# A change to a kernel

A Trainium2 kernel in raw Bass. Each change is traced through the code before it is run; then its result is given, and at the end why.

## The inputs

From the reference program:

~~~python
D_MODEL = 1024
BATCH = 1
SEQ = 512
DEPTH = 1
CHUNK = 64
MIX_WIDTH = D_MODEL
LRU_WIDTH = MIX_WIDTH // 2
ATT_WIDTH = MIX_WIDTH - LRU_WIDTH
LRU_BLOCKS = 8
LRU_BLOCK_W = LRU_WIDTH // LRU_BLOCKS
CONV_W = 4
LRU_C = 8.0
ATT_HEADS = 8
ATT_HEAD_DIM = ATT_WIDTH // ATT_HEADS
Q_BLOCK = 128
D_FF = -(-8 * D_MODEL // (3 * 256)) * 256
IN_COLS = 2 * LRU_WIDTH + 3 * ATT_WIDTH
EPS = 1e-6
CONV_WIDTH = D_MODEL // 2
CONV_GROUPS = 8
CONV_K = 3
ATTN_HEADS = 8
HEAD_DIM = 64
ATTN_WIDTH = ATTN_HEADS * HEAD_DIM
N_BRANCH = 2
FFN_HIDDEN = 2816
FFN_CONV_K = 3
IN_SPLITS = (CONV_WIDTH, CONV_WIDTH, CONV_WIDTH, ATTN_WIDTH, ATTN_WIDTH, ATTN_WIDTH, ATTN_HEADS, N_BRANCH * D_MODEL)
IN_WIDTH = sum(IN_SPLITS)
_drawn_inputs = setup_inputs
def setup_inputs(seed=0):
    out = dict(first_inputs(seed))
    for name, value in second_inputs(seed + 1).items():
        if name != "x":
            out[name + "_2"] = value
    return out
def setup_inputs(seed=0):
    import zlib
    import numpy as np
    out = dict(_drawn_inputs(seed))
    spreads = {}
    factors = {'b_rg': 8.0,
     'b_ig': 8.0,
     'norm_mix_g_2': 2.859,
     'b_gate_2': 8.0,
     'norm_ffn_g_2': 12.461,
     'norm_f_g_2': 7.704}
    for name, (base, spread) in spreads.items():
        noise = np.random.default_rng([zlib.crc32(name.encode()), seed]).standard_normal(out[name].shape)
        drawn = base * np.exp(spread * noise) if base else spread * noise
        out[name] = __import__('jax').numpy.asarray(drawn.astype(out[name].dtype))
    for name, factor in factors.items():
        out[name] = (out[name] * factor).astype(out[name].dtype)
    return out
~~~

## The kernel

This version passes the check below. Parts that the changes do not touch are left out, as marked.

~~~python
from contextlib import ExitStack
import concourse.bass as bass
from concourse import mybir
F32 = mybir.dt.float32
F32R = mybir.dt.float32r
BF16 = mybir.dt.bfloat16
ALU = mybir.AluOpType
ACT = mybir.ActivationFunctionType
P = 128
TOKENS = 512
D = 1024
DC = D // P
TB = TOKENS // P
WIDTH = 512
# ... lines 15 to 19 left out
EPS = 1e-6
# ... lines 21 to 26 left out
CAUSAL = sum(TOKENS - P * b for b in range(TB))
HALF = TOKENS // 2
KH = FC // 2
KEY_AT = [512, 128, 1024, 0]
QUERY_AT = [896, 1024, 512, 0]
# ... lines 32 to 45 left out
SLABS = []
HOME = []
def _add(w, kind, k0, nk, c0, nc_, home=None):
    SLABS.append((w, kind, k0, nk, c0, nc_))
    HOME.append(home or ("raw", sum(h[0] == "raw" for h in HOME), 0))
    return len(SLABS) - 1
def _cols_a(w, c0, n):
    first = len(SLABS)
    for j in range(n // COLS_A):
        _add(w, "A", 0, DC, c0 + j * COLS_A, COLS_A)
    return first
SUBS = [(0, 4), (4, 4), (8, 3)]
PRODUCTS = [("x", 0, (0, 0), (0, 0)),
            ("x", 1, (0, 1), (0, 1)),
            ("raw", 0, (1, 0), (1, 0)),
            ("x", 2, (1, 1), (0, 0)),
            ("y", 0, (1, 1), (1, 0)),
            ("y", 1, (0, 1), (0, 1)),
            ("x", 3, (1, 0), (1, 1))]
N_PARTS = len(PRODUCTS) * len(SUBS)
PRODUCT_BANK = [4, 6, 4, 0, 6, 2, 0]
MIX2_ORDER = [4, 5, 6, 7, 0, 1, 2, 3]
def _seven(w):
    first = len(SLABS)
    for place, stage, (kh, nh), _ in PRODUCTS:
        for j, (k0, nk) in enumerate(SUBS):
            _add(w, "B", kh * KH + k0, nk, nh * WIDTH, WIDTH, (place, j, stage) if place != "raw" else None)
    return first
S_LX = _cols_a("w_in", 0, WIDTH)
# ... lines 75 to 110 left out
S_DOWN = _seven("w_ffn_out")
# ... lines 112 to 125 left out
MIX_COLS = [WIDTH, 2 * WIDTH, 0, F_AT + HEADS, F_AT + HEADS + WIDTH, F_AT + HEADS + D, F_AT + HEADS + D + WIDTH]
# ... lines 127 to 142 left out
S_O2 = _cols_a("w_o_2", 0, D)
# ... lines 144 to 171 left out
S_DOWN2 = _seven("w_down_2")
N_SLABS = len(SLABS)
# ... lines 174 to 267 left out
def two_blocks(nc, t, out):
    with ExitStack() as ctx:
        def sb(name, shape, dt=F32, where=None):
            return (where or ctx).enter_context(nc.sbuf_tensor(name, shape, dt))
        def sem(name):
            return ctx.enter_context(nc.semaphore(name))
# ... lines 274 to 291 left out
        small = sb("small", [P, 64])
# ... lines 293 to 382 left out
        xnat = sb("xnat", [P, TB, D], F32, act_scope)
        act_scope.close()
        gain_out = nc.alloc_sbuf_tensor_at("gain_out", [P, D], F32, offset=x_base + 4 * 3 * WIDTH)
        junk = nc.alloc_sbuf_tensor_at("junk", [P, WIDTH], F32, offset=x_base + 4 * 3 * WIDTH + 4 * D)
        f_rows = nc.dram_tensor("f_rows", (HEADS, TOKENS), F32, kind="Internal").ap()
        psum = ctx.enter_context(nc.psum_tensor("psum", [P, 8, TOKENS], F32))
        x_in = [sem(f"x_in{b}") for b in range(TB)]
# ... lines 390 to 410 left out
        slab_done = sem("slab_done")
# ... lines 412 to 436 left out
        product_kept, rest_begun, half_done = sem("product_kept"), sem("rest_begun"), sem("half_done")
        xn_sq, xn_mean = sem("xn_sq"), sem("xn_mean")
# ... lines 439 to 443 left out
        f_stored, negf_in = sem("f_stored"), sem("negf_in")
        gate_pre, gate_ready = sem("gate_pre"), sem("gate_ready")
        s_done, s_max, p_exp, p_ready2, pt_done, pt_ready = sem("s_done"), sem("s_max"), sem("p_exp"), sem("p_ready2"), sem("pt_done"), sem("pt_ready")
        pv2_done = sem("pv2_done")
        up_scaled, up_tap, up_conv, up_silu = sem("up_scaled"), sem("up_tap"), sem("up_conv"), sem("up_silu")
# ... lines 449 to 455 stand in the diff
        def tap_col(tap, chunk):
            return par[:, bass.ds(chunk + (NROWS + tap * 2 * FC), 1)]
        z_sems = {"xz_in": xz_in, "xz_added": xz_added, "rz_in": rz_in, "yz_in": yz_in, "yz_added": yz_added, "second_in": second_in}
        def mix_chain(i):
            place = v2[:, 0:2] if i % 3 == 0 else v2[:, 2:4] if i % 3 == 1 else gc[:, 0:2] if i == 2 else rstd[:, 0:2]
# ... lines 461 to 469 left out
        def xg2_block(kh, th):
            return xg2[:, kh * WC:(kh + 1) * WC, th * HALF:(th + 1) * HALF]
        def home(s, n):
# ... lines 473 to 488 left out
            if s >= S_DOWN2 and (place, at) == ("y", 2):
                return y_last[:, 0:n]
            return (x_buf if place == "x" else y_buf)[at][:, 0:n]
        def landed(s, step=0):
# ... lines 493 to 498 left out
            second = s >= S_DOWN2
# ... lines 500 to 504 left out
        def quarter(n):
            kh, th = PRODUCTS[n // 3][3]
            k0, nk = SUBS[n % 3]
            return hid[:, kh * KH + k0:kh * KH + k0 + nk, th * HALF:(th + 1) * HALF]
        def xg_block(kh, th):
            return xg[:, kh * WC:(kh + 1) * WC, th * HALF:(th + 1) * HALF]
        def part_view(x, n):
            k0, nk = SUBS[n % 3]
            return x[:, k0 * HALF:(k0 + nk) * HALF].rearrange("p (k n) -> p k n", k=nk)
        def down_count(s):
            if S_DOWN <= s < S_K2:
                return s - S_DOWN + 1
            return s - S_DOWN2 + 1 + N_PARTS if s >= S_DOWN2 else 0
# ... lines 518 to 524 left out
        def act_block(x, kh, th):
            return x[:, kh * WC:(kh + 1) * WC, th * HALF:(th + 1) * HALF]
# ... lines 527 to 529 left out
        def hid_block(i, th):
            return hid[:, 2 * i:2 * i + 2, th * HALF:(th + 1) * HALF]
# ... lines 532 to 535 left out
        def _(sp):
            def load_slab(s, i=None):
                w, kind, k0, nk, c0, nc_ = SLABS[s]
# ... lines 539 to 544 left out
                dst = home(s, nk * nc_).rearrange("p (k n) -> p k n", k=nk)
                sp.dma_start(dst, src).then_inc(landed(s)[0], 16)
# ... lines 547 to 654 left out
            for s in range(S_DOWN2, N_SLABS):
# ... lines 656 to 658 left out
                if s == S_DOWN2:
                    sp.wait_ge(w_lo_ready, second_at("p6", LAST - 2) + 1)
                    sp.wait_ge(slab_done, second_at("p3", LAST - 1) + 1)
                if s == S_DOWN2 + 6:
                    sp.wait_ge(w_lo_ready, S_DOWN2)
                if s == S_DOWN2 + 12:
                    sp.wait_ge(slab_done, S_DOWN2)
                if s == S_DOWN2 + 14:
                    sp.wait_ge(xn_turned, 2)
# ... lines 668 to 678 stand in the diff
            g.memset(ident[:], 0.0).then_inc(ident_zeroed, 1)
            pool.wait_ge(ident_zeroed, 1)
            g.affine_select(out=ident[:], in_=ident[:], compare_op=ALU.not_equal, fill=1.0, base=0,
                            pattern=[[-1, P]], channel_multiplier=1).then_inc(ident_set, 1)
            g.memset(ones[:], 1.0).then_inc(const_set, 1)
            g.memset(eps[:, 0:1], EPS).then_inc(const_set, 1)
            g.memset(eps[:, 1:2], EPS * EPS).then_inc(const_set, 1)
# ... lines 686 to 701 left out
            def add_block(s):
                w, _, k0, nk, c0, nc_ = SLABS[s]
                place, at, stage = HOME[s]
                if stage:
                    used = (S_DOWN2 if s >= S_DOWN2 else S_DOWN) + 3 * [p[:2] for p in PRODUCTS].index((place, stage - 1)) + at
                    pool.wait_ge(w_lo_half, down_count(used))
                    pool.wait_ge(w_lo_ready, used + 1)
                    src = t[w][0].rearrange("(k p) n -> p k n", p=P)[:, k0:k0 + nk, c0:c0 + nc_]
                    g.dma_start(home(s, nk * nc_).rearrange("p (k n) -> p k n", k=nk), src,
                                accum_op=ALU.add).then_inc(landed(s)[0], 16)
            n = 0
            for rs in ((N_MIX,), (N_LRU,), (N_ATT,), (N_FFN,), (N_FINAL, N_MIX2)):
                if rs[0] == N_FINAL:
                    for kind, i in UP_ORDER:
                        if kind in NEXT_OF:
                            pool.wait_ge(w_lo_ready, up_at(kind, i) + 1)
                            s = up_at(NEXT_OF[kind], i)
                            w, _, k0, nk, c0, nc_ = SLABS[s]
                            src = t[w][0].rearrange("(k p) n -> p k n", p=P)[:, k0:k0 + nk, c0:c0 + nc_]
                            g.dma_start(home(s, nk * nc_).rearrange("p (k n) -> p k n", k=nk), src,
# ... lines 722 to 738 left out
                if rs[0] == N_FINAL:
                    for kind, i in MIX_ORDER:
                        if kind in NEXT_OF:
                            pool.wait_ge(w_lo_ready, mix_at(kind, i) + 1)
                            s = mix_at(NEXT_OF[kind], i)
                            w, _, k0, nk, c0, nc_ = SLABS[s]
                            src = t[w][0].rearrange("(k p) n -> p k n", p=P)[:, k0:k0 + nk, c0:c0 + nc_]
                            g.dma_start(home(s, nk * nc_).rearrange("p (k n) -> p k n", k=nk), src,
# ... lines 747 to 783 left out
            for kind, i in SECOND_UP_ORDER:
                if kind in NEXT_OF:
                    pool.wait_ge(w_lo_ready, second_at(kind, i) + 1)
                    s = second_at(NEXT_OF[kind], i)
                    w, _, k0, nk, c0, nc_ = SLABS[s]
# ... lines 789 to 794 left out
        def _(act):
# ... lines 796 to 809 left out
            def square(src, scale=1.0):
# ... lines 811 to 813 left out
                A(sq[:, n % 2], src, ACT.Square, scale=scale).then_inc(sq_ready, 1)
                state["sq"] += 1
            def split_act(q, hi, src, gain, free=None):
# ... lines 817 to 819 left out
                A(hi, src, ACT.Copy, scale=gain).then_inc(act_hi_ready, 1)
            def root(r, src):
                act.wait_ge(ssq_done, r + 1)
                A(rstd[:, RSTD_AT[r]], src, ACT.Sqrt, bias=eps[:, 0:1],
                  scale=1.0 / (WIDTH if r in (N_LRU, N_ATT) else D)).then_inc(root_done, 1)
# ... lines 825 to 837 left out
            A(small[:, 0:4], par[:, AT["lru_lambda"]:AT["lru_lambda"] + WC], ACT.Abs).then_inc(lam_abs, 1)
            act.wait_ge(lam_abs, 1)
            A(small[:, 4:8], small[:, 0:4], ACT.Exp, scale=-1.0).then_inc(lam_exp, 1)
            for s in range(0, S_V + 1):
# ... lines 842 to 848 left out
                if 2 <= s < 2 + WC:
# ... lines 850 to 854 left out
                    A(gate_t[:, c % 2], psum[:, b + 2], ACT.Sigmoid, bias=col("b_rg", c)).then_inc(act_step, 1)
                    A(gate_i[:, c % 2], psum[:, b + 3], ACT.Sigmoid, bias=col("b_ig", c)).then_inc(gate_read, 1)
# ... lines 857 to 859 left out
                    A(gate_t[:, c % 2], gate_t[:, c % 2], ACT.Tanh, scale=decay[:, c:c + 1]).then_inc(tanh_done, 1)
                    act.wait_ge(tanh_done, c + 1)
                    A(root_t[:, c % 2], gate_t[:, c % 2], ACT.Sqrt).then_inc(root_t_done, 1)
# ... lines 863 to 866 left out
            def log_part(h):
# ... lines 868 to 872 left out
                A(z, z, ACT.Exp, scale=-1.0).then_inc(act_step, 1)
                act.wait_ge(act_step, WC + h + 1)
                A(z, z, ACT.Ln, bias=1.0).then_inc(z_log, 1)
# ... lines 876 to 918 left out
            for c in range(DC):
                A(xg[:, c], xT[:, c], ACT.Copy, scale=col("norm_ffn", c)).then_inc(xg_ready, 1)
            act.wait_ge(rstd_ready, TURN[N_FFN] + 1)
            for th in range(2):
                for m in range(2):
                    A(rstd[:, 1 + th, m * HALF:(m + 1) * HALF], rstd[:, 0, th * HALF:(th + 1) * HALF], ACT.Copy).then_inc(r_doubled, 1)
# ... lines 925 to 927 left out
            def split_part(n, s_down=S_DOWN):
# ... lines 929 to 933 left out
                if made is not None:
                    act.wait_ge(sum_made, made + n % 3 + 1 + (12 if s_down == S_DOWN2 else 0))
# ... lines 936 to 1005 left out
            for c in range(DC):
                A(xg2[:, c], xT[:, c], ACT.Copy, scale=gain_both[:, c:c + 1]).then_inc(xg_ready, 1)
# ... lines 1008 to 1011 left out
            A(rstd[:, RSTD_AT[N_MIX2]], rstd[:, RSTD_AT[N_MIX2]], ACT.Sqrt, bias=eps[:, 1:2], scale=1.0 / D).then_inc(root_done, 1)
# ... lines 1013 to 1024 left out
            def sigmoids(i, nh):
                n = 2 * (i - FIRST_GATE) + 1 - nh
                act.wait_ge(gate_pre, n + 1)
                for j in range(2):
                    m = 2 * n + j
                    A((gc if m < DC else ga)[:, m % DC], mix_result(i, nh)[:, j], ACT.Sigmoid,
                      bias=col("b_gate_2", m)).then_inc(gate_ready, 1)
# ... lines 1032 to 1037 left out
            A(fsum[:, 1], fsum[:, 1], ACT.Exp, scale=-1.0).then_inc(f_exp, 1)
            act.wait_ge(f_exp, 1)
            A(fsum[:, 1], fsum[:, 1], ACT.Ln, bias=1.0).then_inc(f_ln, 1)
# ... lines 1041 to 1046 left out
            for e in range(S_MIX, S_V2):
# ... lines 1048 to 1052 left out
                if (kind, i) == ("p0", FIRST_GATE):
                    act.wait_ge(pair_made, 2)
                    for c in range(WC):
                        A(conv_u[:, c], conv_p[:, c], ACT.Copy, scale=col("conv_mix_w_2", 2 * WC + c)).then_inc(first_tap, 1)
# ... lines 1057 to 1066 left out
            def exps(h):
                for n, i in enumerate(QUERY_ORDER):
                    act.wait_ge(s_max, TB * h + n + 1)
                    part = probs[:, h % 2, QUERY_AT[i]:QUERY_AT[i] + P * (i + 1)]
                    k = 4 * (h % 2) + i
                    A(part, part, ACT.Exp, bias=small[:, 16 + k:17 + k], scale=-1.0, accum_out=small[:, 32 + k:33 + k]).then_inc(p_exp, 1)
# ... lines 1073 to 1075 left out
            for h in range(HEADS):
# ... lines 1077 to 1081 left out
                if h == 6:
                    act.wait_ge(s_max, 3 * TB)
# ... lines 1084 to 1108 left out
            def first_taps(i, side):
                own, to = (0, 2) if side == 0 else (4, 0)
                for j in range(2):
                    act.wait_ge(up_scaled, 4 * i + 2 * side + j + 1)
                    A(tmp[:, to + j], tmp[:, own + j], ACT.Copy, scale=tap_col(2, 2 * i + side * FC + j)).then_inc(up_tap, 1)
# ... lines 1114 to 1120 left out
            def quarter_hi(q):
                if q == 0:
                    act.wait_ge(xg_ready, 3 * DC)
                    act.wait_ge(half_done, 2)
# ... lines 1125 to 1128 left out
            def keep_second(kind, i):
# ... lines 1130 to 1138 left out
                if kind == "p2":
                    act.wait_ge(*((z_rest, n - 1) if i > SECOND_SEVEN else (sums_lo_ready, 12)))
                    A(ups(i)[:, :, 0:HALF], pair(psum[:, UP_BANK["p2"]]), ACT.Copy).then_inc(z_n0, 1)
            def gate_taps(i):
# ... lines 1143 to 1146 left out
                for j in range(2):
                    A(gate_conv[:, j], gates[:, j], ACT.Copy, scale=tap_col(2, 2 * i + j)).then_inc(up_tap, 1)
            def up_taps(i):
                act.wait_ge(z_n1, PAIRS + i - SECOND_SEVEN + 1)
                act.wait_ge(up_conv, 4 * i)
                for j in range(2):
                    A(hid[:, 2 * i + j], ups(i)[:, j], ACT.Copy, scale=tap_col(2, FC + 2 * i + j)).then_inc(up_tap, 1)
# ... lines 1154 to 1182 left out
            for e in range(S_UP + 2 * SECOND_SEVEN + 1, S_DOWN2):
# ... lines 1184 to 1192 left out
                if (kind, i) == ("up1", LAST):
                    act.wait_ge(slab_done, e + 1)
                    act.wait_ge(up_conv, 4 * (LAST - 1) + 2)
                    for j in range(2):
                        A(gates[:, j], psum[:, LAST_CONV_BANKS[j]], ACT.Copy, scale=tap_col(2, FC + 2 * LAST + j)).then_inc(last_scaled, 1)
# ... lines 1198 to 1209 left out
                if (kind, i) == ("gate1", LAST):
                    act.wait_ge(slab_done, e + 1)
                    for j in range(2):
                        A(hid[:, 2 * LAST + j], psum[:, LAST_GATE_BANKS[j]], ACT.Copy, scale=tap_col(2, 2 * LAST + j)).then_inc(last_scaled, 1)
# ... lines 1214 to 1217 left out
                if (kind, i) == ("p5", LAST - 1):
                    act.wait_ge(slab_done, e + 1)
                    act.wait_ge(up_hidden, 12)
                    for n in range(3):
                        split_part(n, S_DOWN2)
            nc.scalar.preload_act_table(ACT.Sqrt)
            def square_rows(u):
                b, half = UNITS[u]
                act.wait_ge(xn_sum, u + 1)
                if u:
# ... lines 1228 to 1233 stand in the diff
            def scale_row(b):
                half = b // 2
                act.wait_ge(xn_gained, b + 1)
                act.wait_ge(xn_inverse, b + 1)
                part = xnat[:, b, half * WIDTH:(half + 1) * WIDTH]
                A(part, part, ACT.Copy, scale=small[:, 52 + b:53 + b]).then_inc(xn_scaled, 1)
            for n in range(N_PARTS - 1):
                split_w(S_DOWN2 + n + 2)
                split_part(n + 3, S_DOWN2)
                if n in (2, 5):
                    act.wait_ge(up_hidden, 2 * LAST)
                    act.wait_ge(ffn_hidden, 2 * FFN_STEPS + 2)
                    act.wait_ge(slab_done, S_DOWN2 + n + 1)
                    keep_product(PRODUCT_BANK[n // 3], tmp[:, 2 * (n // 3):2 * (n // 3) + 2])
                if n in (1, 4):
                    k = (n - 1) // 3
                    act.wait_ge(xn_turned, k + 1)
                    A(xnat[:, 2 * k:2 * k + 2].rearrange("p b d -> p (b d)"),
                      psum[:, 0:4].rearrange("p b n -> p (b n)"), ACT.Copy).then_inc(xn_ready, 1)
                if n in (9, 15, 18):
                    for u in {9: (0, 1), 15: (2, 3), 18: (4, 5)}[n]:
                        square_rows(u)
                if n == 16:
                    row_root(0)
# ... lines 1258 to 1269 stand in the diff
            steps = {"n": 0, "evicted": 0, "mid": 4 * SECOND_SEVEN}
            def mark(ins):
                steps["n"] += 1
                ins.then_inc(dve_step, 1)
            def settle():
# ... lines 1275 to 1281 left out
            def split_w(s, i=None):
                if s >= N_SLABS:
# ... lines 1284 to 1301 left out
            def finished(s, i=None):
                dve.wait_ge(slab_done, s + 1 + (0 if i is None else 2 * i))
# ... lines 1304 to 1322 left out
            def decay_rate():
                dve.wait_ge(par_ready, 2)
                mark(V.tensor_tensor(gain_both[:, :], par[:, AT["norm_final"]:AT["norm_final"] + DC],
# ... lines 1326 to 1328 left out
                mark(V.tensor_scalar(small[:, 8:12], small[:, 4:8], 2.0, None, ALU.add))
                settle()
                mark(V.reciprocal(small[:, 8:12], small[:, 8:12]))
                settle()
                mark(V.tensor_tensor(small[:, 12:16], small[:, 8:12], small[:, 4:8], ALU.mult))
                settle()
                mark(V.tensor_tensor(small[:, 16:20], small[:, 12:16], small[:, 12:16], ALU.mult))
                settle()
                mark(V.tensor_scalar(small[:, 20:24], small[:, 16:20], 1.0 / 19, None, ALU.mult))
                for k in range(17, 1, -2):
                    settle()
                    mark(V.scalar_tensor_tensor(small[:, 20:24], small[:, 20:24], 1.0 / k, small[:, 16:20], ALU.add, ALU.mult))
                settle()
                mark(V.scalar_tensor_tensor(small[:, 20:24], small[:, 20:24], 1.0, small[:, 12:16], ALU.add, ALU.mult))
                mark(V.tensor_scalar(small[:, 24:28], lam, 0.0, -4.0, ALU.min, ALU.mult))
                settle()
                V.scalar_tensor_tensor(decay[:, :], small[:, 20:24], 8.0, small[:, 24:28], ALU.mult, ALU.add).then_inc(decay_ready, 1)
            def conv(c):
                mark(V.tensor_scalar(xc[:, c], lx[:, c], col("conv_w", 3 * WC + c), col("conv_b", c), ALU.mult, ALU.add))
                for d in range(1, 4):
# ... lines 1349 to 1351 left out
                    if d < 3:
                        mark(ins)
# ... lines 1354 to 1400 left out
            V.tensor_copy(small[:, 32:32 + TB], psum[:, 7, 0:TB]).then_inc(row_read, 1)
# ... lines 1402 to 1423 left out
            for b in (2, 3):
                V.tensor_scalar(v[:, b], bank(S_V + 1, b), small[:, 32 + b:33 + b], None, ALU.mult).then_inc(v_read, 1)
# ... lines 1426 to 1493 left out
            def split_part(n, second=0):
                if n >= N_PARTS:
                    return
                dve.wait_ge(part_hi_ready, n + 1 + N_PARTS * second)
# ... lines 1498 to 1602 left out
            def block_of(kh, th, j):
                k0, nk = SUBS[j]
                return hid[:, kh * KH + k0:kh * KH + k0 + nk, th * HALF:(th + 1) * HALF]
            def make_sum(n, second=0):
# ... lines 1607 to 1610 left out
                dst, one, two = ((k0b, k0b, k1b), (k0a, k0a, k0b), (k1a, k1a, k0a), (k0b, k1b, k0a))[n // 3]
                V.tensor_tensor(dst, one, two, ALU.subtract).then_inc(sum_made, 1)
# ... lines 1613 to 1619 left out
            for n in range(N_PARTS - 1):
# ... lines 1621 to 1637 left out
                if n == 17:
# ... lines 1639 to 1642 left out
                    for m in range(WC):
                        V.tensor_tensor(xT[:, WC + m, HALF:], xT[:, WC + m, HALF:], rest[:, m], ALU.add).then_inc(src_ready, 1)
# ... lines 1645 to 1650 left out
            for m in range(WC):
                pos = WC + m
                if m == 0:
                    dve.wait_ge(half_done, 1)
                if m == 2:
                    finished(S_K2 - 1)
                V.tensor_tensor(xT[:, m, HALF:], psum[:, PRODUCT_BANK[6] + m // 2, m % 2 * HALF:(m % 2 + 1) * HALF],
                                xT[:, m, HALF:], ALU.add).then_inc(src_ready, 1)
# ... lines 1659 to 1710 left out
            V.tensor_copy(small[:, 52:52 + TB], psum[:, bank_of(GROUP[S_K2]) + 3, 0:TB]).then_inc(row_read, 1)
# ... lines 1712 to 1731 left out
            def recombine_mix(kind, i):
# ... lines 1733 to 1741 left out
                if kind == "p2":
                    if i == 0:
                        dve.wait_ge(sums_lo_ready, 8)
                    V.tensor_tensor(b[:, :, 0:HALF], pair(psum[:, UP_BANK["p2"]]), row_factor(0), ALU.mult).then_inc(z_n0, 1)
                if kind == "p3":
# ... lines 1747 to 1751 left out
                    V.tensor_tensor(a[:, :, 0:HALF], pair(psum[:, UP_BANK["p4"]]), pair(rest), ALU.add).then_inc(z_m0, 1)
                    dve.wait_ge(z_m0, n)
                    scaled(a[:, :, 0:HALF], 0)
                if kind == "p5":
# ... lines 1756 to 1758 left out
                    V.tensor_tensor(a[:, :, HALF:], pair(rest), pair(k1), ALU.add).then_inc(z_m1, 1)
                    dve.wait_ge(z_m1, n)
                    scaled(a[:, :, HALF:], 1)
                if kind == "p6":
                    bank6 = OUT_BANKS[0] if i == MIXES - 1 else UP_BANK["p6"]
                    V.tensor_tensor(b[:, :, HALF:], pair(psum[:, bank6]), pair(rest), ALU.subtract).then_inc(z_n1, 1)
                    dve.wait_ge(z_n1, n)
                    scaled(b[:, :, HALF:], 1)
            def out_product(n):
                dve.wait_ge(gate_ready, 2 * (n + 1))
                for j in range(2):
                    ins = V.tensor_tensor(gc[:, 2 * n + j], psum[:, OUT_BANKS[j]], gc[:, 2 * n + j], ALU.mult)
                    ins.then_inc(early_read, 1) if j else mark(ins)
# ... lines 1772 to 1814 left out
            def largest(h):
# ... lines 1816 to 1820 left out
                for n, i in enumerate(QUERY_ORDER):
                    dve.wait_ge(s_done, 3 * h + (1, 2, 2, 3)[n])
                    w = P * (i + 1)
                    V.tensor_tensor_reduce(out=probs[:, h % 2, QUERY_AT[i]:QUERY_AT[i] + w],
                                           in0=head_columns(h)[:, QUERY_AT[i]:QUERY_AT[i] + w], in1=neg_f[:, h, 0:w],
                                           scale=-1.0, scalar=3.0e38, op0=ALU.add, op1=ALU.min,
                                           accum_out=small[:, at + i:at + i + 1]).then_inc(s_max, 1)
            def normalise(h):
                at = 32 + 4 * (h % 2)
                for n, i in enumerate(QUERY_ORDER):
                    dve.wait_ge(p_exp, TB * h + n + 1)
                    mark(V.reciprocal(small[:, at + 8 + i:at + 9 + i], small[:, at + i:at + i + 1]))
                    settle()
                    part = probs[:, h % 2, QUERY_AT[i]:QUERY_AT[i] + P * (i + 1)]
                    V.tensor_scalar(part, part, small[:, at + 8 + i:at + 9 + i], None, ALU.mult).then_inc(p_ready2, 1)
# ... lines 1836 to 1839 left out
            for b in (2, 3):
                V.tensor_scalar(v2[:, b], bank(S_V2 + 1, b), small[:, 52 + b:53 + b], None, ALU.mult).then_inc(v_read, 1)
# ... lines 1842 to 1948 left out
            def recombine_second(kind, i):
                n = PAIRS + i - SECOND_SEVEN + 1
                if kind == "p3":
# ... lines 1952 to 1957 left out
                    V.tensor_tensor(gates[:, :, 0:HALF], pair(psum[:, UP_BANK["p4"]]), pair(rest_2), ALU.add).then_inc(z_m0, 1)
                if kind == "p5":
# ... lines 1960 to 1962 left out
                    V.tensor_tensor(gates[:, :, HALF:], pair(rest_2), pair(kept_1), ALU.add).then_inc(z_m1, 1)
                if kind == "p6":
                    b = LAST_GATE_BANKS[0] if i == LAST - 1 else UP_BANK["p6"]
                    V.tensor_tensor(ups(i)[:, :, HALF:], pair(psum[:, b]), pair(rest_2), ALU.subtract).then_inc(z_n1, 1)
# ... lines 1967 to 2003 left out
            for e in range(S_UP + 2 * SECOND_SEVEN + 1, S_DOWN2):
                kind, i = SECOND_UP_ORDER[e - S_UP]
                finished(e)
# ... lines 2007 to 2039 left out
            split_w(S_DOWN2 + 2)
# ... lines 2041 to 2047 left out
            def rows_product(p):
                b = PRODUCT_BANK[p]
                return psum[:, b:b + 2]
            rest, p1, p5 = tmp[:, 4:6], tmp[:, 0:2], tmp[:, 2:4]
            xr = [[xnat[:, 2 * th:2 * th + 2, nh * WIDTH:(nh + 1) * WIDTH] for nh in range(2)] for th in range(2)]
            def gain_early(b):
                half, u = b // 2, (0, 1, 4, 5)[b]
                dve.wait_ge(xn_sq, u + 1)
# ... lines 2056 to 2068 stand in the diff
                                       ALU.mult, ALU.mult).then_inc(xn_out, 1)
            for n in range(N_PARTS - 1):
                if n < 12:
                    make_sum(n, 1)
                finished(S_DOWN2 + n)
                if n:
                    split_w(S_DOWN2 + n + 2)
                split_part(n + 3, 1)
                if n == 8:
                    dve.wait_ge(xn_ready, 1)
                    V.tensor_tensor(xr[0][0], rows_product(2), xr[0][0], ALU.add).then_inc(xn_sum, 2)
                if n == 11:
                    dve.wait_ge(product_kept, 4)
                    V.tensor_tensor(rest, rows_product(3), p1, ALU.subtract).then_inc(rest_begun, 1)
                    dve.wait_ge(rest_begun, 2)
                    dve.wait_ge(xn_ready, 2)
                    mark(V.tensor_tensor(xr[1][1], xr[1][1], p5, ALU.add))
                    settle()
                    mark(V.tensor_tensor(xr[0][1], xr[0][1], rest, ALU.add))
                    dve.wait_ge(gain_in, 16)
                    gain_early(0)
                    gain_early(1)
                if n == 14:
                    settle()
                    V.tensor_tensor(xr[0][1], rows_product(4), xr[0][1], ALU.add).then_inc(xn_sum, 2)
                if n == 16:
                    row_mean(0)
                    row_mean(1)
                if n == 17:
                    mark(V.tensor_tensor(rest, rows_product(5), rest, ALU.add))
                    settle()
# ... lines 2100 to 2122 stand in the diff
            sems = {"evicted": evicted, "lg_ready": lg_ready, "ffn_gate": ffn_gate, "ffn_up": ffn_up,
                    "gate_pre": gate_pre, "src_ready": src_ready, "up_scaled": up_scaled}
            def wait_freed(g, more=0):
                name, count = freed(g)
                pe.wait_ge(sems[name], count + more)
# ... lines 2128 to 2136 left out
            def product(dst, stationary, moving, first, last, after_one=None, after_two=None):
                ins = mm(dst, stationary[0], moving[0], start=first, stop=False)
                if after_one:
                    after_one(ins)
                ins = mm(dst, stationary[0], moving[1], start=False, stop=False)
                if after_two:
                    after_two(ins)
                return mm(dst, stationary[1], moving[0], start=False, stop=last)
            def w_part(s, k, c0, n):
                at = k * SLABS[s][5] + c0
                return w_at(w_hi, s, at, n), w_at(w_lo, s, at, n)
            def act_part(chunk, t0=0, n=TOKENS):
                return act_hi[:, chunk, t0:t0 + n], act_lo[:, chunk, t0:t0 + n]
            def slab_a(s, q=None, part=act_part, order=range(DC), ahead=lambda pos: None, bank=None, half=None):
                wait_w(s)
                b = bank_of(GROUP[s]) if bank is None else bank
                for pos, k in enumerate(order):
# ... lines 2154 to 2156 left out
                    for j in range(SLABS[s][5] // P):
                        ins = product(psum[:, b + j], w_part(s, k, j * P, P), part(k), pos == 0, pos == DC - 1)
# ... lines 2159 to 2161 left out
            def slab_b(s, part, q=None, order=(0, 1, 2, 3), ahead=lambda m: None):
# ... lines 2163 to 2167 left out
                for m in order:
                    ahead(m)
                    for k in range(WC):
                        ins = product(psum[:, b + m], w_part(s, k, m * P, P), part(k), k == 0, k == WC - 1)
                ins.then_inc(slab_done, 1)
            def slab_v(s, part, before=lambda k: None, first=range(TB), ahead=lambda tb: None):
                wait_w(s)
                if part == 0:
                    wait_banks(GROUP[s])
                b = bank_of(GROUP[s])
                for k in range(ROWS_B):
                    before(k)
                    for tb in first if k == 0 else range(TB):
                        if k == 0:
                            ahead(tb)
                        ins = product(psum[:, b + tb], act_part(ROWS_B * part + k, tb * P, P), w_part(s, k, 0, WIDTH),
                                      part == 0 and k == 0, part == 1 and k == ROWS_B - 1)
# ... lines 2185 to 2190 left out
            def turn_row(row, bank):
                for tb in range(TB):
# ... lines 2193 to 2200 left out
            for tb in range(TB):
                pe.wait_ge(x_in[tb], 16)
                for c in range(DC):
# ... lines 2204 to 2206 left out
                    if tb == TB - 1:
# ... lines 2208 to 2245 left out
            def scores_kq(h):
# ... lines 2247 to 2249 left out
                for kb in (1, 3, 0, 2):
# ... lines 2251 to 2253 left out
                    dst = columns(h, KEY_AT[kb], n)
# ... lines 2255 to 2258 left out
            def suffix(h):
                pairs = [(kb, jb) for kb in (0, 1, 3, 2) for jb in range(kb, TB)]
                def part(kb, jb, source, kind):
# ... lines 2262 to 2350 left out
            def seven_up(s, kind, bank, sums=(s_hi, s_lo)):
                for k in range(WC):
# ... lines 2353 to 2357 left out
                    for m in range(2):
                        dst = psum[:, bank, m * HALF:(m + 1) * HALF]
                        wh, wl = w_part(s, k, m * P, P)
# ... lines 2361 to 2421 left out
            def seven_product(n, k, m):
                at, k0 = PRODUCT_BANK[n // 3], SUBS[n % 3][0]
                dst = psum[:, at + m // 2, m % 2 * HALF:(m % 2 + 1) * HALF]
                fresh = n % 3 == 0 and n // 3 not in (2, 4) and k == 0 and m % 2 == 0
                hi, lo = (x[:, (k0 + k) * HALF:(k0 + k + 1) * HALF] for x in (part_hi, part_lo))
                wh, wl = w_part(S_DOWN + n, k, m * P, P)
# ... lines 2428 to 2433 left out
            for n in range(N_PARTS):
# ... lines 2435 to 2446 left out
                nk = SUBS[n % 3][1]
# ... lines 2448 to 2453 left out
                else:
                    wait_w(S_DOWN + n)
                    for m in range(4):
                        for k in range(nk):
                            ins = seven_product(n, k, m)
                        if m == 1:
                            ins.then_inc(half_done, 1)
# ... lines 2461 to 2522 left out
            def scores_qk(h):
# ... lines 2524 to 2527 left out
                for i in QUERY_ORDER:
# ... lines 2529 to 2531 left out
                    dst = columns(h, QUERY_AT[i], n)
                    mm(dst, queries[:, i * P:(i + 1) * P], k2[:, c, 0:n], start=i != 0, stop=False,
                       skip_group_check=True)
                    ins = mm(dst[:, i * P:n], ident_bf[:], mask_qk[:], start=False, stop=True, skip_group_check=True)
                    if i != 2:
                        ins.then_inc(s_done, 1)
            def turn_probs(h):
                pe.wait_ge(s_max, TB * (h + 1))
                for n, i in enumerate(QUERY_ORDER):
                    pe.wait_ge(p_ready2, TB * h + n + 1)
# ... lines 2542 to 2556 left out
            for tb in (2, 3, 0, 1):
# ... lines 2558 to 2560 left out
                for k in range(ROWS_B):
                    ins = product(psum[:, bank_of(GROUP[S_V2]) + tb], act_part(ROWS_B + k, tb * P, P), w_part(S_V2 + 1, k, 0, WIDTH),
# ... lines 2563 to 2567 left out
            def branch_part(m):
# ... lines 2569 to 2571 left out
                for k in range(WC - 1):
                    product(psum[:, bank_of(GROUP[S_OA2]) + m], w_part(S_OA2, k, m * P, P), act_part(WC + k), k == 0, False)
# ... lines 2574 to 2588 left out
            for m in (1, 2, 3, 0):
                for k in range(WC - 1 if m else 0, WC):
                    ins = product(psum[:, bank_of(GROUP[S_OA2]) + m], w_part(S_OA2, k, m * P, P), act_part(WC + k), k == 0, k == WC - 1)
            ins.then_inc(slab_done, 1)
            slab_b(S_OA2 + 1, lambda k: act_part(WC + k))
            for s in range(S_O2, S_UP):
# ... lines 2595 to 2597 left out
                    one_column(bank_of(GROUP[s]) + 2)
                slab_a(s, q=C_M2 if s == S_O2 else None, part=lambda k: (m_hi[:, k], m_lo[:, k]))
            def turn_x(k):
                for tb in range(2):
                    for c in range(DC):
# ... lines 2603 to 2614 stand in the diff
            assert bank_of(GROUP[S_DOWN2]) == bank_of(GROUP[S_DOWN]) == 4
            wait_banks(GROUP[S_UP])
            one_column(bank_of(GROUP[S_UP]) + 2)
            slab_a(S_UP, q=C_UP2, ahead=lambda pos: sum_squares(N_FFN2, bank_of(GROUP[S_UP]) + 3) if pos == DC - 2 else None)
            wait_banks(GROUP[S_UP + 1])
            slab_a(S_UP + 1)
            for s in range(S_UP + 2, S_UP + 2 * SECOND_SEVEN):
                wait_banks(GROUP[s])
                slab_a(s, half=half_done if s == S_UP + 2 * SECOND_SEVEN - 1 else None)
# ... lines 2624 to 2634 left out
            for n in range(N_PARTS):
                wait_half(S_DOWN2 + n)
                pe.wait_ge(part_lo_ready, n + 1 + N_PARTS)
# ... lines 2638 to 2644 left out
                    pe.wait_ge(product_kept, 4)
                if n == 18:
                    pe.wait_ge(rest_begun, 2)
                nk = SUBS[n % 3][1]
                if n < N_PARTS - 1:
                    for k in range(nk):
                        if k == nk // 2:
                            wait_w(S_DOWN2 + n)
                        for m in range(2):
# ... lines 2654 to 2663 stand in the diff
                    pe.wait_ge(z_rest2, PAIRS + SECOND_SEVENS)
                    pe.wait_ge(conv_done, WC + 4)
                    turn_x(0)
                if n == 4:
                    pe.wait_ge(xn_ready, 1)
# ... lines 2669 to 2673 left out
def kernel(**inputs):
# ... lines 2675 to 2683 left out
    out = nc.dram_tensor("out", (1, TOKENS, D), F32, kind="ExternalOutput").ap()
# ... lines 2685 to 2687 left out
~~~

## The check

Each version is built for the chip and then run in the instruction-level simulator with its race detector on. The run must end, and the outputs must be finite and agree with the reference within bounds. A version can fail by a data race, a semaphore race, a deadlock, NaN or inf, wrong values, a read of memory that it has not written, or a refusal by the build. The simulator fills memory that was never written with NaN and refuses most reads of bytes that still belong to an earlier tile.

## Change 1, to the kernel above

~~~diff
--- before.py
+++ after.py
@@ -449,7 +449,7 @@
         up_mid = sem("up_mid")
         up_hidden = sem("up_hidden")
         xn_gained, xn_scaled = sem("xn_gained"), sem("xn_scaled")
-        xn_inverse = sem("xn_inverse")
+        xn_inverse, xn_rest = sem("xn_inverse"), sem("xn_rest")
         xn_turned, xn_ready, xn_sum, xn_root, xn_out, stored = sem("xn_turned"), sem("xn_ready"), sem("xn_sum"), sem("xn_root"), sem("xn_out"), sem("stored")
         def col(name, j, n=P):
             return par[0:n, AT[name] + j:AT[name] + j + 1]
@@ -668,11 +668,15 @@
                 load_slab(s)
             sp.dma_start(gain_out[:, :], t["norm_f_g_2"].rearrange("(a d) -> a d", a=1).broadcast_to([P, D])).then_inc(gain_in, 16)
             out_rows = out[0].rearrange("(b p) d -> p b d", p=P)
-            for b in range(TB):
+            for b in range(TB - 1):
                 sp.wait_ge(xn_scaled, b + 1)
                 sp.wait_ge(xn_out, b + 1)
                 sp.dma_start(out_rows[:, b, :], xnat[:, b, :]).then_inc(stored, 16)
-            sp.wait_ge(stored, 16 * TB)
+            sp.wait_ge(xn_out, TB)
+            sp.dma_start(out_rows[:, TB - 1, 0:WIDTH], xnat[:, TB - 1, 0:WIDTH]).then_inc(stored, 16)
+            sp.wait_ge(xn_scaled, TB)
+            sp.dma_start(out_rows[:, TB - 1, WIDTH:], xnat[:, TB - 1, WIDTH:]).then_inc(stored, 16)
+            sp.wait_ge(stored, 16 * (TB + 1))
         @block.gpsimd
         def _(pool):
             g = nc.gpsimd
@@ -1228,6 +1232,16 @@
                     act.wait_ge(xn_sq, u)
                 A(junk[:, :], xnat[:, b, half * WIDTH:(half + 1) * WIDTH], ACT.Square,
                   accum_out=small[:, 8 + TB * half + b:9 + TB * half + b]).then_inc(xn_sq, 1)
+            def square_half(q):
+                act.wait_ge(xn_sum, 8 + q)
+                act.wait_ge(xn_sq, 7 + q)
+                A(junk[:, 0:HALF], xnat[:, TB - 1, q * HALF:(q + 1) * HALF], ACT.Square,
+                  accum_out=small[:, 56 + q:57 + q]).then_inc(xn_sq, 1)
+            def last_root(b):
+                act.wait_ge(xn_rest, b - 1)
+                act.wait_ge(xn_sq, 7 if b == 2 else 9)
+                A(small[:, 48 + b:49 + b], small[:, 10:11] if b == 2 else small[:, 57:58], ACT.Sqrt,
+                  bias=small[:, 56 + b:57 + b], scale=1.0 / D).then_inc(xn_root, 1)
             def row_root(b):
                 act.wait_ge(xn_mean, b + 1)
                 A(small[:, 48 + b:49 + b], small[:, 48 + b:49 + b], ACT.Sqrt, bias=eps[:, 0:1], scale=1.0 / D).then_inc(xn_root, 1)
@@ -1258,12 +1272,13 @@
                     row_root(1)
             scale_row(0)
             scale_row(1)
-            for n in range(3):
-                if n < 2:
-                    square_rows(6 + n)
-                if n >= 1:
-                    row_root(n + 1)
-                    scale_row(n + 1)
+            square_rows(6)
+            last_root(2)
+            square_half(0)
+            square_half(1)
+            last_root(3)
+            scale_row(2)
+            scale_row(3)
         @block.vector
         def _(dve):
             V = nc.vector
@@ -2056,13 +2071,14 @@
                 part = xnat[:, b, half * WIDTH:(half + 1) * WIDTH]
                 V.tensor_tensor(part, part, gain_out[:, half * WIDTH:(half + 1) * WIDTH], ALU.mult).then_inc(xn_gained, 1)
             def row_mean(b):
-                dve.wait_ge(xn_sq, (3, 4, 7, 8)[b])
+                dve.wait_ge(xn_sq, b + 3)
                 V.tensor_tensor(small[:, 48 + b:49 + b], small[:, 8 + b:9 + b], small[:, 8 + TB + b:9 + TB + b], ALU.add).then_inc(xn_mean, 1)
-            def row_out(b):
+            def row_inverse(b):
                 dve.wait_ge(xn_root, b + 1)
                 V.reciprocal(small[:, 52 + b:53 + b], small[:, 48 + b:49 + b]).then_inc(xn_inverse, 1)
+            def row_out(b):
                 dve.wait_ge(xn_inverse, b + 1)
-                dve.wait_ge(xn_sum, (3, 4, 7, 8)[b])
+                dve.wait_ge(xn_sum, (3, 4, 7, 9)[b])
                 half = 1 - b // 2
                 part = xnat[:, b, half * WIDTH:(half + 1) * WIDTH]
                 V.scalar_tensor_tensor(part, part, small[:, 52 + b:53 + b], gain_out[:, half * WIDTH:(half + 1) * WIDTH],
@@ -2100,23 +2116,31 @@
                     V.tensor_tensor(xr[1][1], xr[1][1], rest, ALU.add).then_inc(xn_sum, 2)
                     mark(V.tensor_tensor(xr[1][0], xr[1][0], rest, ALU.subtract))
                 if n == 18:
-                    row_out(0)
-                    row_out(1)
+                    for b in range(2):
+                        row_inverse(b)
+                        row_out(b)
                 if n == 19:
                     gain_early(2)
-                    gain_early(3)
+                    dve.wait_ge(xn_sq, 6)
+                    V.tensor_scalar(small[:, 58:59], small[:, 14:15], 1.0 / D, EPS, ALU.mult, ALU.add).then_inc(xn_rest, 1)
+                    mark(V.tensor_scalar(small[:, 59:60], small[:, 15:16], 1.0 / D, EPS, ALU.mult, ALU.add))
                     settle()
-            for n in range(3):
-                if n == 0:
-                    dve.wait_ge(half_done, 3)
-                if n == 1:
-                    finished(N_SLABS - 1)
-                if n < 2:
-                    part = xnat[:, 2 + n, 0:WIDTH]
-                    V.tensor_tensor(part, psum[:, PRODUCT_BANK[6] + n], part, ALU.add).then_inc(xn_sum, 1)
-                if n:
-                    row_mean(n + 1)
-                    row_out(n + 1)
+            def add_last(b, c0, n):
+                part = xnat[:, b, c0:c0 + n]
+                V.tensor_tensor(part, psum[:, PRODUCT_BANK[6] + b - 2, c0:c0 + n], part, ALU.add).then_inc(xn_sum, 1)
+            dve.wait_ge(half_done, 3)
+            add_last(2, 0, WIDTH)
+            gain_early(3)
+            dve.wait_ge(half_done, 4)
+            add_last(3, 0, HALF)
+            finished(N_SLABS - 1)
+            add_last(3, HALF, HALF)
+            row_inverse(2)
+            dve.wait_ge(xn_sq, 8)
+            V.scalar_tensor_tensor(small[:, 59:60], small[:, 56:57], 1.0 / D, small[:, 59:60], ALU.mult, ALU.add).then_inc(xn_rest, 1)
+            row_out(2)
+            row_inverse(3)
+            row_out(3)
         @block.tensor
         def _(pe):
             mm = nc.tensor.matmul
@@ -2603,12 +2627,12 @@
                         ins = nc.tensor.transpose(psum[:, 2 * tb + c // 4, (c % 4) * P:(c % 4 + 1) * P],
                                                   xT[:, c, (2 * k + tb) * P:(2 * k + tb + 1) * P], ident[:])
                 ins.then_inc(xn_turned, 1)
-            def rows_product(n, k, m):
-                dst = psum[:, PRODUCT_BANK[n // 3] + m]
+            def rows_product(n, k, m, c0=0, cols=WIDTH):
+                dst = psum[:, PRODUCT_BANK[n // 3] + m, c0:c0 + cols]
                 fresh = n % 3 == 0 and n // 3 not in (2, 4) and k == 0
                 at = (SUBS[n % 3][0] + k) * HALF + m * P
                 hi, lo = part_hi[:, at:at + P], part_lo[:, at:at + P]
-                wh, wl = w_part(S_DOWN2 + n, k, 0, WIDTH)
+                wh, wl = w_part(S_DOWN2 + n, k, c0, cols)
                 mm(dst, hi, wh, start=fresh, stop=False, skip_group_check=True)
                 mm(dst, hi, wl, start=False, stop=False, skip_group_check=True)
                 return mm(dst, lo, wh, start=False, stop=True, skip_group_check=True)
@@ -2654,10 +2678,13 @@
                             ins = rows_product(n, k, m)
                 else:
                     wait_w(S_DOWN2 + n)
-                    for m in range(2):
+                    for k in range(nk):
+                        ins = rows_product(n, k, 0)
+                    ins.then_inc(half_done, 1)
+                    for c0 in (0, HALF):
                         for k in range(nk):
-                            ins = rows_product(n, k, m)
-                        if m == 0:
+                            ins = rows_product(n, k, 1, c0, HALF)
+                        if c0 == 0:
                             ins.then_inc(half_done, 1)
                 ins.then_inc(slab_done, 1)
                 if n == 1:
~~~

### Trace

1. The hunks in order.
- Semaphores: `xn_rest` is added.
- SP: the store of row block 3 is split into two halves behind `xn_out` 4 and `xn_scaled` 4; the final wait is `stored` 80.
- ACT: new `square_half` (`junk[:, 0:256]`, `small` 56, 57) and `last_root` (reads `small` 10 or 57, bias 58 or 59, writes 50 or 51).
- ACT tail: new order of squares, roots and scales.
- DVE: `row_mean` waits `b + 3`; `row_inverse` is split off; `row_out(3)` waits `xn_sum` 9.
- DVE tail: `small` 58, 59 are written; `gain_early(3)` moves; `add_last` reads `psum` banks 0 and 1.
- PE: `rows_product` takes a column range.
- PE last part (n = 20): bank 1 is written in two column halves, with one more `half_done` increment.

2. PE, n = 20. `N_PARTS` = 21, `n // 3` = 6, `PRODUCT_BANK[6]` = 0, `SUBS[2]` gives `nk` = 3.
- m = 0: nine matmuls into `psum[:, 0, 0:512]`, then `half_done` goes to 3. The old code's wait `half_done, 3` for this point confirms two earlier increments.
- c0 = 0: nine matmuls into `psum[:, 1, 0:256]`, then `half_done` goes to 4.
- c0 = 256: nine matmuls into `psum[:, 1, 256:512]`, then `slab_done` is incremented.
No `pe.wait_ge` stands between the c0 = 0 group and the c0 = 256 group.
Does the split disturb accumulation? `fresh` needs `n % 3 == 0`, and 20 % 3 = 2, so every matmul has `start=False`. The bits were set over all 512 columns at n = 18, so both halves add onto their partial sums. `w_part(..., c0, cols)` offsets `k * 512 + c0` with 256 columns, matching `dst`.

3. DVE reads of PSUM. `psum` is `[P, 8, TOKENS]` fp32, so index 1 is 512 × 4 = 2048 bytes, exactly one bank; columns 0:256 and 256:512 lie in the same bank, on all 128 partitions.
- `add_last(2, 0, WIDTH)` after `half_done` 3 reads bank 0 while PE writes bank 1: different banks.
- `add_last(3, 0, HALF)` after `dve.wait_ge(half_done, 4)` reads `psum[:, 1, 0:256]`.
- `add_last(3, HALF, HALF)` after `finished(N_SLABS - 1)` reads the rest once PE is done.
Is the second read ordered against PE's writes to `psum[:, 1, 256:512]`? `half_done` 4 fires on completion of the last c0 = 0 matmul. PE goes straight on to nine more matmuls in bank 1. DVE waits for `slab_done` only after issuing the read, and PE waits on nothing from DVE. The instruction before the read, `gain_early(3)`, waits `xn_sq` 6, which does not depend on the last PE group. The Trainium skill, "PSUM — Partial Sum Buffer", states that a TensorE write and a VectorE read on the same bank and quadrant collide even at disjoint columns, raise `PSUM_COLLISION`, and must be guarded by bank, not by address. The read of bank 1 and the nine writes to bank 1 are unordered: a PSUM bank conflict.

4. `xn_sum` and `xn_sq` counts. `xn_sum`: 2 at n = 8, 4 at n = 14, 6 at n = 17, then 7, 8, 9 from the three `add_last` calls. `xn_sq`: `square_rows` 0 to 5 give 6, `square_rows(6)` waits `xn_sum` 7 and gives 7, `square_half(0)` waits `xn_sum` 8 and `xn_sq` 7 and gives 8, `square_half(1)` waits 9 and 8 and gives 9. The `xn_sq` waits also order the successive writes of `junk`. `UNITS` is left out; the tuple `(0, 1, 4, 5)` in `gain_early` puts units 4, 5 at rows 2, 3, half 1, so their sums are at `8 + 4 + b` = 14, 15, and unit 6 at row 2, half 0, column 10. These match the new reads.

5. New `small` columns. Column 58 is written after `dve.wait_ge(xn_sq, 6)` from column 14, with `xn_rest` going to 1; `last_root(2)` waits `xn_rest` 1 and `xn_sq` 7. It computes sqrt(s10/D + s14/D + EPS), the old value. Column 59 is written from column 15 under `mark`, then `settle()` orders it before the later read-modify-write. That instruction waits `xn_sq` 8 for column 56 and brings `xn_rest` to 2; `last_root(3)` waits `xn_rest` 2 and `xn_sq` 9 and reads 57 with bias 59. The sum covers columns 512:1024, 0:256 and 256:512 of row 3. All indices are below 64, and all operands are fp32 `[128, 1]` in SBUF.

6. Deadlock? DVE order: add 2, `gain_early(3)`, two adds, `row_inverse(2)` (`xn_root` 3), wait `xn_sq` 8, `xn_rest` 2, `row_out(2)`, `row_inverse(3)` (`xn_root` 4), `row_out(3)`. ACT order: square 6, root 2, half 0, half 1, root 3, scale 2, scale 3. Root 2 needs `xn_rest` 1 and square 6, both earlier. Half 0 and 1 need `xn_sum` 8 and 9, which DVE posts before it waits on ACT. Root 3 needs `xn_rest` 2, posted before `row_inverse(3)`. Scales 2 and 3 need `xn_gained` 3, 4 and `xn_inverse` 3, 4, none waiting on a scale. The chain has no cycle.

7. In-place writes of `xnat`. `row_out(2)` rewrites row 2, columns 0:512, after `xn_inverse` 3, which follows root 2, which waited `xn_sq` 7. `row_out(3)` follows `xn_inverse` 4, root 3 and `xn_sq` 9, so both half squares have read. `gain_early(3)` rewrites row 3, columns 512:1024, after `xn_sq` 6. The subtract into `xr[1][0]` at n = 17 is marked and settled before `add_last`.

8. Stores. Row 3, columns 0:512, is finished by `row_out(3)` (`half = 1 - 3 // 2` = 0), `xn_out` 4. Columns 512:1024 are finished by `scale_row(3)`, `xn_scaled` 4. Five DMAs of 16 make 80 = `16 * (TB + 1)`, and only the full count is waited for.

9. Weighing. Counts, values and stores close in steps 4 to 8, and step 2 shows nothing for the build to refuse. One fault remains, from step 3: the VectorE read of `psum[:, 1, 0:256]` has no order against the matmuls into `psum[:, 1, 256:512]`. The missing order is structural and holds on every schedule. The remaining doubt is whether the detector tracks by bank rather than by bytes; the check names bank conflicts among data races. The forecast is a data race on PSUM bank 1.

Verdict before the run: it fails with a data race (chance of passing: 12 in 100).

### Result

The version failed with a data race.

~~~text
PsumBankConflict: PSUM bank conflict (core 0): DVE READ(psum) and the earlier PE WRITE(psum) both use PSUM bank 1, partitions 0-31, and nothing orders them: the earlier instruction is PE instruction #7626 and engine DVE is only synchronized with PE instructions through #7617.
Prior Instruction I-13802 :  PE Matmult out=[dt.float32@psum_set+768:[[4096, 128], [1, 256]]] in=[dt.float32r@w_hi_set+3328:[[4096, 128], [1, 256]], dt.float32r@part_lo_set+2688:[[2816, 128], [1, 128]]] start_tensor_calc=False stop_tensor_calc=True tile_size=(128, 128) tile_position=(0, 0)  update:S[slab_done]++1
Current Instruction I-5316 : DVE TensorTensor wait:S[half_done]>=4 out=[dt.float32@xnat_set+3072:[[4096, 128], [1, 256]]] in=[dt.float32@psum_set+512:[[4096, 128], [1, 256]], dt.float32@xnat_set+3072:[[4096, 128], [1, 256]]] op=AluOpType.add  update:S[xn_sum]++1
~~~

## Trying a fix

Step 3 found this fault: PE #7626, nine past the synchronized #7617, is the last write at `psum_set+768`, while the DVE add reads `psum_set+512` in bank 1. PE must wait for that read, `xn_sum` 8, before the second column half; both halves and both adds stay.

~~~diff
--- before.py
+++ after.py
@@ -2687,4 +2687,5 @@
                         if c0 == 0:
                             ins.then_inc(half_done, 1)
+                            pe.wait_ge(xn_sum, 8)
                 ins.then_inc(slab_done, 1)
                 if n == 1:
~~~

`xn_sum` reaches 8 only when the first half add has completed, so the later bank 1 writes follow its read; `slab_done` orders the second read. The new risk is deadlock, but that add needs only `half_done` 4 and `gain_early(3)` only `xn_sq` 6, both independent of the held matmuls. The ninth increment comes after them. A fault hidden behind the first, such as a left-out use of `small` 56 to 59, remains possible but unlikely. Chance of passing: 90 in 100.

The patched version passed the check.

The pass confirms that the bank 1 conflict is gone and that no deadlock follows; the patched version was not run on a chip. The patch cures the fault but gives up the overlap of row 3's first half add with the last nine matmuls. PE also waits behind `gain_early(3)`, which could stand after that add. "The ninth increment" is false: `xn_sum` reaches 9 at its sixth increment, the first three being by 2.

## Why change 1 failed

Two engines that use one PSUM bank and quadrant must be ordered, even at disjoint columns. The rule comes from the Trainium skill, "PSUM — Partial Sum Buffer", and the message agrees. Before the change, `finished(N_SLABS - 1)` stood before any read of this last product in bank 1.

On a chip an overlap raises `PSUM_COLLISION` and can return wrong reads, by the same skill page; overlap is likely here (not run).

The trace in hindsight. The forecast was right, and step 3 decided it. The result settles step 9's doubt: for two engines in PSUM the detector tracks by bank and quadrant, not by bytes. Step 9's remark that "the check names bank conflicts among data races" is false as printed: the check lists a data race and does not mention bank conflicts; only the result shows that one is reported under that head.

Step 6 holds one false phrase, "which DVE posts before it waits on ACT": `gain_early(3)` waits on `xn_sq` 6, posted by ACT, before `xn_sum` reaches 8 and 9. That count was already awaited at n = 19, so no cycle follows.

Step 1 puts the writes of `small` 58 and 59 in the DVE tail. In the diff column 58 is written, and column 59 first written, in the loop at n = 19; only the second write of 59 stands in the tail. The order that step 5 checks is not affected.

Step 4 inferred `UNITS`, and steps 5 and 7 relied on `settle()`; the definition of the first and the body of the second are left out. The patched version keeps the waits and `small` columns of steps 4 to 8 and adds one PE wait, so they hold in the simulator. No second fault was named.

To carry over. When a matmul output is split by columns so that another engine can read the first piece early, check that the pieces lie in different PSUM banks (or quadrants), that the reader waits for the last write to that bank, or that the next write to that bank waits for the read. A semaphore on the first piece alone does not order the read against the later writes.
